# Rework of the row-maximum pass in the FoX attention: causal diagonal blocks batched four to a PSUM bank, with a matching segment table and reductions

A Trainium2 kernel in raw Bass, reviewed for correctness before it was run.

## The reference

~~~python
import jax, jax.numpy as jnp
from jax import lax
import numpy as np
D_MODEL = 1024
BATCH = 1
SEQ = 1024
DEPTH = 2
N_META = 16
HEAD_DIM = 64
N_HEADS = D_MODEL // HEAD_DIM
N_A_LAYERS = DEPTH // 2
N_B_LAYERS = DEPTH - N_A_LAYERS
DECAY_LORA = 64
ICLR_LORA = 64
VRES_LORA = 32
Q_BLOCK = 128
NORM_EPS = 1e-6
GN_EPS = 64e-5
A_IN_WIDTH = 4 * D_MODEL + DECAY_LORA + ICLR_LORA
kernel_name = "yoco_rwkv7_fox_hybrid"
def rmsnorm(x, g):
    xf = x.astype(jnp.float32)
    xf = xf * lax.rsqrt(jnp.mean(xf * xf, axis=-1, keepdims=True) + NORM_EPS)
    return xf.astype(x.dtype) * g
def token_shift(u, mu):
    prev = jnp.pad(u, ((0, 0), (1, 0), (0, 0)))[:, :-1]
    return u + mu * (prev - u)
def wkv7_scan(r, decay, k, v, kk, a):
    B, T, H, N = r.shape
    def step(S, inp):
        r_t, w_t, k_t, v_t, kk_t, a_t = inp
        sa = jnp.einsum('bhij,bhj->bhi', S, -kk_t)
        S = (S * w_t[:, :, None, :]
             + sa[..., None] * (kk_t * a_t)[:, :, None, :]
             + v_t[..., None] * k_t[:, :, None, :])
        y = jnp.einsum('bhij,bhj->bhi', S, r_t)
        return S, y
    xs = tuple(jnp.moveaxis(t.astype(jnp.float32), 1, 0) for t in (r, decay, k, v, kk, a))
    S0 = jnp.zeros((B, H, N, N), jnp.float32)
    _, ys = lax.scan(step, S0, xs)
    return jnp.moveaxis(ys, 0, 1)
def rwkv7_layer(h, v_first, norm, w_in, mu, decay_up, decay_bias, iclr_up, iclr_bias,
                vres_up, vres_bias, k_k, k_a, r_k, gn_w, gn_b, w_out):
    B, T, D = h.shape
    H, N = N_HEADS, HEAD_DIM
    xn = rmsnorm(h, norm)
    proj = token_shift(xn @ w_in, mu)
    r = proj[..., :D]
    k = proj[..., D:2 * D]
    v = proj[..., 2 * D:3 * D]
    z = proj[..., 3 * D:4 * D]
    w_lo = proj[..., 4 * D:4 * D + DECAY_LORA]
    a_lo = proj[..., 4 * D + DECAY_LORA:4 * D + DECAY_LORA + ICLR_LORA]
    w_log = -jax.nn.softplus(-(decay_bias + jnp.tanh(w_lo) @ decay_up).astype(jnp.float32)) - 0.5
    decay = jnp.exp(-jnp.exp(w_log))
    a = jax.nn.sigmoid(iclr_bias + a_lo @ iclr_up)
    if v_first is None:
        v_first = v
    else:
        vres_lo = proj[..., 4 * D + DECAY_LORA + ICLR_LORA:]
        v = v + (v_first - v) * jax.nn.sigmoid(vres_bias + vres_lo @ vres_up)
    kk = (k * k_k).reshape(B, T, H, N)
    kkf = kk.astype(jnp.float32)
    kk = (kkf / jnp.maximum(jnp.sqrt(jnp.sum(kkf * kkf, axis=-1, keepdims=True)), 1e-12)).astype(k.dtype)
    k = k * (1 + (a - 1) * k_a)
    rh = r.reshape(B, T, H, N)
    kh = k.reshape(B, T, H, N)
    vh = v.reshape(B, T, H, N)
    y = wkv7_scan(rh, decay.reshape(B, T, H, N), kh, vh, kk, a.reshape(B, T, H, N))
    mean = jnp.mean(y, axis=-1, keepdims=True)
    var = jnp.mean(jnp.square(y - mean), axis=-1, keepdims=True)
    y = ((y - mean) * lax.rsqrt(var + GN_EPS)).astype(h.dtype).reshape(B, T, D) * gn_w + gn_b
    bonus = jnp.sum(rh * kh * r_k.reshape(H, N), axis=-1, keepdims=True) * vh
    out = (y + bonus.reshape(B, T, D)) * jax.nn.silu(z)
    return h + out @ w_out, v_first
def head_rmsnorm(x, g):
    xf = x.astype(jnp.float32)
    xf = xf * lax.rsqrt(jnp.mean(xf * xf, axis=-1, keepdims=True) + NORM_EPS)
    return xf.astype(x.dtype) * g
def shared_kv(h, kv_norm, kv_w, kv_f_bias, k_norm):
    B, T, D = h.shape
    kvf = rmsnorm(h, kv_norm) @ kv_w
    k_sh = head_rmsnorm(kvf[..., :D].reshape(B, T, N_HEADS, HEAD_DIM), k_norm)
    v_sh = kvf[..., D:2 * D].reshape(B, T, N_HEADS, HEAD_DIM)
    log_f = jax.nn.log_sigmoid(kvf[..., 2 * D:].astype(jnp.float32) + kv_f_bias)
    c_all = jnp.cumsum(log_f, axis=1)
    return k_sh, v_sh, c_all
def fox_attention(q, k, v, c_all):
    B, S, H, N = q.shape
    T = k.shape[1]
    n_blk = S // Q_BLOCK
    scale = HEAD_DIM ** -0.5
    q_blk = q.reshape(B, n_blk, Q_BLOCK, H, N).transpose(1, 0, 3, 2, 4)
    cq_blk = c_all[:, N_META:].reshape(B, n_blk, Q_BLOCK, H).transpose(1, 0, 3, 2)
    kh = k.transpose(0, 2, 1, 3)
    vh = v.transpose(0, 2, 1, 3)
    ck = c_all.transpose(0, 2, 1)
    key_pos = jnp.arange(T)
    def one_block(args):
        qb, cqb, blk = args
        q_pos = N_META + blk * Q_BLOCK + jnp.arange(Q_BLOCK)
        logits = (jnp.einsum('bhqn,bhkn->bhqk', qb, kh).astype(jnp.float32) * scale
                  + cqb[..., None] - ck[:, :, None, :])
        mask = key_pos[None, :] <= q_pos[:, None]
        logits = jnp.where(mask, logits, -jnp.inf)
        p = jax.nn.softmax(logits, axis=-1)
        return jnp.einsum('bhqk,bhkn->bhqn', p.astype(vh.dtype), vh)
    out = lax.map(one_block, (q_blk, cq_blk, jnp.arange(n_blk)))
    return out.transpose(1, 0, 3, 2, 4).reshape(B, S, H, N)
def fox_layer(h, k_sh, v_sh, c_all, norm, w_in, q_norm, w_out):
    B, S, D = h.shape
    proj = rmsnorm(h, norm) @ w_in
    q = head_rmsnorm(proj[..., :D].reshape(B, S, N_HEADS, HEAD_DIM), q_norm)
    z = proj[..., D:]
    attn = fox_attention(q, k_sh, v_sh, c_all).reshape(B, S, D)
    return h + (attn * jax.nn.silu(z)) @ w_out
def setup_inputs(seed: int = 0) -> dict:
    key = jax.random.key(seed)
    ks = iter(jax.random.split(key, 40))
    D, H, NA, NB = D_MODEL, N_HEADS, N_A_LAYERS, N_B_LAYERS
    def nrm(shape, scale):
        return scale * jax.random.normal(next(ks), shape, jnp.float32)
    def unif(shape):
        return jax.random.uniform(next(ks), shape, jnp.float32, 0.05, 0.95)
    return {
        "x": nrm((BATCH, SEQ, D), 1.0),
        "meta_tokens": nrm((N_META, D), 1.0),
        "a_norm": 1.0 + nrm((NA, D), 0.1),
        "a_w_in": nrm((NA, D, A_IN_WIDTH), D ** -0.5),
        "a_shift_mu": unif((NA, A_IN_WIDTH)),
        "a_vres_down": nrm((NA - 1, D, VRES_LORA), D ** -0.5),
        "a_vres_mu": unif((NA - 1, VRES_LORA)),
        "a_vres_up": nrm((NA - 1, VRES_LORA, D), VRES_LORA ** -0.5),
        "a_vres_bias": 0.5 + nrm((NA - 1, D), 0.1),
        "a_decay_up": nrm((NA, DECAY_LORA, D), 0.5 * DECAY_LORA ** -0.5),
        "a_decay_bias": -0.5 + nrm((NA, D), 0.5),
        "a_iclr_up": nrm((NA, ICLR_LORA, D), ICLR_LORA ** -0.5),
        "a_iclr_bias": nrm((NA, D), 0.1),
        "a_k_k": 0.85 + nrm((NA, D), 0.05),
        "a_k_a": 1.0 + nrm((NA, D), 0.05),
        "a_r_k": nrm((NA, D), 0.1),
        "a_gn_w": 1.0 + nrm((NA, D), 0.1),
        "a_gn_b": nrm((NA, D), 0.02),
        "a_w_out": nrm((NA, D, D), 0.5 * D ** -0.5),
        "kv_norm": 1.0 + nrm((D,), 0.1),
        "kv_w": nrm((D, 2 * D + H), D ** -0.5),
        "kv_f_bias": 3.0 + nrm((H,), 0.5),
        "k_norm": 1.0 + nrm((HEAD_DIM,), 0.1),
        "b_norm": 1.0 + nrm((NB, D), 0.1),
        "b_w_in": nrm((NB, D, 2 * D), D ** -0.5),
        "b_q_norm": 1.0 + nrm((NB, HEAD_DIM), 0.1),
        "b_w_out": nrm((NB, D, D), 0.5 * D ** -0.5),
    }
def reference(x, meta_tokens, a_norm, a_w_in, a_shift_mu, a_vres_down, a_vres_mu, a_vres_up,
              a_vres_bias, a_decay_up, a_decay_bias, a_iclr_up, a_iclr_bias, a_k_k, a_k_a, a_r_k,
              a_gn_w, a_gn_b, a_w_out, kv_norm, kv_w, kv_f_bias, k_norm, b_norm, b_w_in,
              b_q_norm, b_w_out):
    B = x.shape[0]
    meta = jnp.broadcast_to(meta_tokens.astype(x.dtype)[None], (B, N_META, D_MODEL))
    h = jnp.concatenate([meta, x], axis=1)
    v_first = None
    k_sh = v_sh = c_all = None
    for layer in range(DEPTH):
        if layer < N_A_LAYERS:
            l = layer
            if l == 0:
                w_in, mu, vres_up, vres_bias = a_w_in[0], a_shift_mu[0], None, None
            else:
                w_in = jnp.concatenate([a_w_in[l], a_vres_down[l - 1]], axis=1)
                mu = jnp.concatenate([a_shift_mu[l], a_vres_mu[l - 1]], axis=0)
                vres_up, vres_bias = a_vres_up[l - 1], a_vres_bias[l - 1]
            h, v_first = rwkv7_layer(h, v_first, a_norm[l], w_in, mu, a_decay_up[l], a_decay_bias[l],
                                     a_iclr_up[l], a_iclr_bias[l], vres_up, vres_bias, a_k_k[l],
                                     a_k_a[l], a_r_k[l], a_gn_w[l], a_gn_b[l], a_w_out[l])
            if layer == N_A_LAYERS - 1:
                k_sh, v_sh, c_all = shared_kv(h, kv_norm, kv_w, kv_f_bias, k_norm)
                h = h[:, N_META:]
        else:
            j = layer - N_A_LAYERS
            h = fox_layer(h, k_sh, v_sh, c_all, b_norm[j], b_w_in[j], b_q_norm[j], b_w_out[j])
    return h
_drawn_inputs = setup_inputs
def setup_inputs(seed=0):
    import zlib
    import numpy as np
    out = dict(_drawn_inputs(seed))
    spreads = {}
    factors = {'meta_tokens': 3.75,
     'a_decay_up': 3.6,
     'a_iclr_bias': 5.31,
     'a_k_k': 8.0,
     'a_k_a': 4.152,
     'a_gn_b': 8.0,
     'kv_norm': 4.775,
     'kv_f_bias': 2.835,
     'k_norm': 8.0,
     'b_norm': 4.862,
     'b_q_norm': 7.581}
    for name, (base, spread) in spreads.items():
        noise = np.random.default_rng([zlib.crc32(name.encode()), seed]).standard_normal(out[name].shape)
        drawn = base * np.exp(spread * noise) if base else spread * noise
        out[name] = __import__('jax').numpy.asarray(drawn.astype(out[name].dtype))
    for name, factor in factors.items():
        out[name] = (out[name] * factor).astype(out[name].dtype)
    return out
~~~

## The kernel before

This version passed the check below.

Parts that the change does not touch are left out, as marked.

~~~python
from contextlib import ExitStack
import numpy as np
import concourse.bass as bass
from concourse import mybir
F32 = mybir.dt.float32
F32R = mybir.dt.float32r
BF16 = mybir.dt.bfloat16
ALU = mybir.AluOpType
ACT = mybir.ActivationFunctionType
AX = mybir.AxisListType
P = 128
D = 1024
SEQ = 1024
META = 16
T = SEQ + META
HD = 64
H = D // HD
KO = D // P
SEG = 348
TP = 3 * SEG
CH = 64
NT = 9
OFF = NT * P - T
TW = OFF + TP
LORA = 64
A_COLS = 4 * D + 2 * LORA
RMS_EPS = 1e-6
GN_EPS = 64e-5
KK_FLOOR = 1e-12
C_DECAY = float(np.exp(-0.5)) / 2
LN_SCALE = 2.0 ** 20
MASKED = -1e30
SCALE = HD ** -0.5
(Q_MUR, Q_MUK, Q_MUV, Q_MUZ, Q_DB, Q_IB, Q_KK, Q_KA, Q_RK, Q_GW, Q_GB,
 Q_NR, Q_NK, Q_NV, Q_NZ, Q_HDB, Q_HIB, Q_NKA) = range(18)
NQ = 18
ROW_LORA, ROW_AN, ROW_KVN, ROW_BN, ROW_KN, ROW_QN, NROWS = 88, 89, 97, 105, 113, 114, 115
C_LORA = NQ * KO
C_AN, C_KVN, C_BN, C_KN, C_QN, C_NLORA = (C_LORA + 1, C_LORA + 9, C_LORA + 17, C_LORA + 25,
                                          C_LORA + 26, C_LORA + 27)
NCOLS = C_LORA + 28
# ... lines 42 to 197 left out
def build(nc, x, meta, rows, w_in, up, w_out, kv_w, f_bias, b_w_in, b_w_out, ident_d, masks_d, levels_d,
          causal_d, out):
    ctx = ExitStack()
    with ctx:
        def sb(name, shape, dt=F32):
            return ctx.enter_context(nc.sbuf_tensor(name, shape, dt))
        S = Signals(lambda name: ctx.enter_context(nc.semaphore(name)))
        X_LOADED = (S.x_loaded0, S.x_loaded1, S.x_loaded2, S.x_loaded3)
        W_LOADED = (S.w_loaded0, S.w_loaded1)
        O_LOADED, FIN_STORED = (S.o_loaded0, S.o_loaded1), (S.fin_stored0, S.fin_stored1)
        XT_LOADED = (S.xt_loaded0, S.xt_loaded1)
        P_DONE, P_MASKED = (S.p_done0, S.p_done1), (S.p_masked0, S.p_masked1)
        X_DONE, X_COPIED = (S.x_done0, S.x_done1), (S.x_copied0, S.x_copied1)
        H_LOADED, C_ROWS = (S.h_loaded0, S.h_loaded1), (S.c_rows0, S.c_rows1)
        xt_scr = nc.dram_tensor("xt_scr", (P, KO * TP), F32, kind="Internal").ap()
        oa_scr = nc.dram_tensor("oa_scr", (KO, P, TP), F32, kind="Internal").ap()
        ob_scr = nc.dram_tensor("ob_scr", (KO, P, SEQ), F32, kind="Internal").ap()
        c_scr = nc.dram_tensor("c_scr", (H, 2, TP), F32, kind="Internal").ap()
        ident = sb("ident", [P, P])
        identb = sb("identb", [P, P], BF16)
        identf = sb("identf", [P, CH])
        head_ones = sb("head_ones", [P, P])
# ... lines 220 to 222 left out
        levels = sb("levels", [P, 6 * CH])
        causal = sb("causal", [P, 2 * P], BF16)
        params = sb("params", [P, NCOLS])
        pp = sb("pp", [P, NQ])
        cst = sb("cst", [P, 4])
        fb_in = sb("fb_in", [P, 1])
        EPS_RMS, EPS_GN, LN_BACK = (cst[:, i:i + 1] for i in range(3))
# ... lines 230 to 235 left out
        ARENA = 24288
        with nc.sbuf_tensor("arena", [P, ARENA], F32) as arena:
            pass
        ka = [sb(f"ka{e}", [P, TP], F32R) for e in range(2)]
        qa = [sb(f"qa{e}", [P, TP], F32R) for e in range(2)]
        kb2 = [sb(f"kb2{e}", [P, TP], F32R) for e in range(2)]
        qb2 = [sb(f"qb2{e}", [P, TP], F32R) for e in range(2)]
        qc2 = [sb(f"qc2{e}", [P, TP], F32R) for e in range(2)]
        EXTRA = slice(HD, HD + 3)
        ARENA_B = 13848
        arena_b = sb("arena_b", [P, ARENA_B])
        chi, clo = (a[:, 2:4, :, :].rearrange("p s k c -> p (s k c)")[:, 0:TP] for a in (wh, wl))
        ps = ctx.enter_context(nc.psum_tensor("ps", [P, 8, 512], F32))
# ... lines 249 to 261 left out
        dump, row_stat = [carve(D), carve(D)], carve(NT)
        diag = [carve(P if t else META) for t in range(NT)]
        prow = carve(P)
        causal_f = carve(2 * P)
        at[0] = 0
        SEG_T = [(0, META + 2 * P)] + [(META + i * P, META + (i + 2) * P) for i in (2, 4, 6)]
        NSEG, SW = len(SEG_T), META + 2 * P
# ... lines 269 to 297 left out
        mcol = carve_b(KO)
        mpart = carve_b(3 * KO)
        at[0] = 6 * TP
        f_in = carve_b(TP)
# ... lines 302 to 308 left out
        G = [ps[:, 0:3, 0:SEG], ps[:, 3:6, 0:SEG]]
        GO = [ps[:, 1:4, 0:SEG], ps[:, 4:7, 0:SEG]]
        H_SUM = [ps[:, b, 0:SEG] for b in (0, 7, 4)]
        def seg3(a):
            return a.rearrange("p (c t) -> p c t", c=3)
        def param(c, n=1):
            return params[:, c:c + n]
        def q(i):
            return pp[:, i:i + 1]
        def piece(c):
            return slice(c * SEG, (c + 1) * SEG)
        def f32(a):
            return a.bitcast(F32)
        TILE_TOK = [META] + [P] * KO
        TILE_AT = [0] + [META + P * i for i in range(KO)]
        STATS = ((0, 4), (4, NT))
        PARTS_X = [(0, 4), (4, 7), (7, NT)]
        PART_T = [(TILE_AT[a], TILE_AT[b - 1] + TILE_TOK[b - 1]) for a, b in PARTS_X]
        N_XN = len(PARTS_X) * KO
        N_XL = N_XN // 2
        tmp_x = [sq2[i // 2][:, (i % 2) * TP // 2:(i % 2 + 1) * TP // 2] for i in range(4)]
        N_A = 1
        N_AO = N_A + 4 * KO
        N_F = N_AO + KO
        N_B = N_F + 1
        N_BO = N_B + 4 * KO
        A_ORDER = [Q_MUK, Q_MUV, Q_MUR, Q_MUZ]
        UNITS = [(qb_, kt) for qb_ in range(2) for kt in range(4 * qb_ + 5)]
        NU = len(UNITS)
        def unit(w):
            qb_, kt = UNITS[w]
            q0 = max(qb_ * 512, kt * P - META)
            n_q = qb_ * 512 + 512 - q0
            off = META + q0 - kt * P
            return min(P, T - kt * P), q0, n_q, off, max(0, min(P - off, n_q))
        KSEG = [(t, i, 512 * i, min(512 * i + 512, META + (t + 1) * P)) for t in range(KO)
                for i in range(-(-(META + (t + 1) * P) // 512))]
        NS = len(KSEG)
        L_VROW1, L_K, L_SK, L_Q, L_SQ, L_V, L_VROW0, L_Z = 0, 2, 5, 8, 11, 14, 17, 19
        NCH = 22
        B_G, B_SM, B_ST, B_PV = (0, 1), (2, 3), (4, 5), (6, 7)
        FIRST_CHUNKS = [L_K, L_K + 1, L_K + 2, L_Q, L_SK, L_SK + 1, L_SK + 2, L_Q + 1, L_Q + 2, L_V, L_SQ, L_SQ + 1,
                        L_SQ + 2, L_V + 1, L_V + 2, L_VROW0, L_VROW0 + 1, L_Z, L_Z + 1, L_Z + 2]
        def proj_bank(p, j, i):
            if p < 0 and j < 3:
                return ((0, 1, 2), (B_G[0], B_G[1], B_G[0]), (B_ST[0], B_G[1], B_G[0]))[j][i]
            return B_G[((L_K, L_Q, L_V, L_Z)[j] + i) % 2]
        def chunk(p, local):
            if p < 0:
                return FIRST_CHUNKS.index(local)
            return NCH * p + NCH - 2 + local
        GROUPS = [(0, 1), (2, 3), (4,), (5, 6), (7, 8), (9, 10), (11, 12), (13,)]
        def sumsq_bank(p, i, n_):
            return B_SM[i] if i < 2 else B_ST[1] if p < 0 else B_G[n_ % 2]
        M_FIRST = 8
        F_SLOT, F_LOW = 2, 32
        def proj(j, i, *between):
            return [("proj", j, i, 0), *between, ("proj", j, i, 1)]
        def order(e, more):
            maxima = iter([("smax", 1 - e, i) for i in range(NS)])
            def m(n):
                return [next(maxima) for _ in range(n)]
            fill = [[] for _ in GROUPS]
            if e == 0:
                fill[0] = [("vrow", 1, 0), ("vrow", 1, 1), ("stackk", 1), ("stackq", 1)]
                if more:
                    fill[1] = proj(0, 0)
                    fill[2] = m(2) + proj(0, 1, *m(2))
                    fill[3] = m(2) + proj(0, 2, *m(2))
                    fill[4] = ([("sumsq", 0, i) for i in range(3)] + [("den", 1), ("rsq", 0)] + proj(1, 0, *m(2)) + m(1))
# ... lines 379 to 415 left out
        def first_round():
            def of(j):
                return sum([proj(j, i) for i in range(3)], [])
            z, maxima = of(3), [("smax", 0, i) for i in range(NS)]
            steps = (of(0) + [("forget",)] + proj(1, 0) + [("sumsq", 0, i) for i in range(3)]
                     + [("rsq", 0), ("norm", 0)] + proj(1, 1) + [("forgotten",)] + proj(1, 2) + [("stackk", 0)]
# ... lines 422 to 426 left out
        FIRST_LEVEL, LATE_LEVEL, LAST_LEVEL = 2, 4, 5
        B_SY, B_R, B_P, B_M, B_GA = 0, (1, 2), 3, (4, 5), (6, 7)
        B_P_PAIR = (B_R[1], B_P)
        X_, XT_ = 0, 1
        M_N, M_NT = 0, 1
        x_banks = ps[:, B_M[0]:B_M[1] + 1, :].rearrange("p b c -> p (b c)")
        S_COLS, Y_AT, META_AT = slice(0, CH), 4 * CH, 6 * CH
        HALVES = (slice(0, CH), slice(CH, P))
        A_BA, A_BR, A_KA, A_KR = (slice(i * CH, (i + 1) * CH) for i in range(4))
        R_A, R_B, R_K, R_V, R_Q = range(5)
        AFTER_A = 3 * 4 * KO
# ... lines 438 to 441 left out
        def blocks(s_):
            return [(2 * j + e, j, e) for j, _ in tiles(s_) for e in range(2)]
        def a_banks(part):
            return B_P_PAIR if part == (0,) else B_M
        def p_cols(x, n=1):
            return slice(x * CH, (x + n) * CH)
# ... lines 448 to 451 left out
        def local_cols(u):
            c0 = (u if u < 3 else 2 - u % 2) * P
            return slice(c0, c0 + P)
        def tiles_before(p, s_):
            return NT * p + (2 * s_ + 1 if s_ else 0)
# ... lines 457 to 464 left out
        PARTS = ((0, 3), (3, 6), (6, KO))
        FRONT_IN = [[("decay",), ("k", 0)],
# ... lines 467 to 472 left out
        FRONT_ONLY = ([("low",)] + FRONT_IN[0] + FRONT_IN[1] + [("first", 2, 0), ("first", 2, 1)] + FRONT_IN[2]
                      + [("first", 3, 0), ("first", 3, 1)] + sum(FRONT_IN[3:5], []) + FRONT_IN[5][:2] + [("rsqrt",)]
                      + FRONT_IN[5][2:] + FRONT_IN[6])
        EARLY = [[], [("n1",)], [("n2",), ("q",)], [("p", 2)], [("x", 2)], [("p", 3)], [("x", 3)]]
        LATE = [[("p", 4)], [("x", 4)], [("p", 5)], [("x", 5)], [], [("wu",)], [("mm",)]]
        BOTH = [[], [("n1x4",)], [("n2qp5",)], [("p2x5",)], [], [("p3wu",)], []]
        CHAIN = [[("chain", 1)], [("chain", 2)], [("chain", 3)], [("y",)], [], [], []]
# ... lines 480 to 513 left out
        Y_PARTS = ((0, SEG_T[1][1]), SEG_T[2], SEG_T[3])
# ... lines 515 to 559 left out
        def _(sp_):
# ... lines 561 to 564 left out
            sync.dma_start(prow[0:NROWS, :], rows).then_inc(S.consts_loaded, 16)
            sync.dma_start(xrow[0][0:META, :], meta).then_inc(X_LOADED[0], 16)
            for t in range(2, NT, 2):
                if t >= 4:
                    sync.wait_ge(X_LOADED[t % 4], 16 * (t // 4))
                sync.dma_start(xrow[t], x[(t - 1) * P:t * P, :]).then_inc(X_LOADED[t % 4], 16)
            def load_w(n, src, slot, wait):
                if wait is not None:
                    sync.wait_ge(S.w_lo, wait)
                    if not isinstance(wait, int):
# ... lines 575 to 624 left out
            def load_h(m):
                if m >= 2:
                    sync.wait_ge(S.fin_sum, m - 1)
                sync.dma_start(hres[m % 2], xt_scr[:, m * TP + META:m * TP + T]).then_inc(H_LOADED[m % 2], 16)
            load_h(0)
            load_h(1)
# ... lines 631 to 642 left out
        def _(pool):
# ... lines 644 to 665 left out
            def round_pool(p, s_, steps):
# ... lines 667 to 671 left out
                for st_ in steps:
# ... lines 673 to 694 left out
                    elif kind == "amat" and st_[1] == (1, 2):
                        n_j, nb, xs = len(tiles(s_)), len(blocks(s_)), xs2[s_ % 2]
                        pool.wait_ge(S.ab_masked, 5 * p + s_ + 2)
                        pool.tensor_tensor(xs[:, XT_, 0:nb, :].rearrange("p (j e) t -> p e j t", e=2),
                                           am2[s_ % 2][:, :, 0:n_j, A_BA],
                                           levels[:, M_NT * CH:(M_NT + 1) * CH].unsqueeze(1).unsqueeze(1)
                                           .to_broadcast([P, 2, n_j, CH]), ALU.mult).then_inc(S.n_ready, 1)
                        pool.wait_ge(S.n_masked, NSEG * p + s_ + 1)
                        pool.tensor_tensor(pm2[0][:, 0:nb, :], xs[:, X_, 0:nb, :],
# ... lines 704 to 776 left out
            for e in range(2):
                pool.memset(f32(qc2[e][HD:HD + 1, :]), 0.0).then_inc(S.setup_bp, 1)
            pool.wait_ge(S.setup_bp, 8)
            scale_b(0, 3)
# ... lines 781 to 825 left out
        def _(act):
            def split_hi(slot, loaded, scaled, hi_free, width=P, slot_hi=None):
# ... lines 828 to 831 left out
                if hi_free is not None:
                    act.wait_ge(S.proj_done, hi_free + AFTER_A)
                act.activation(wh[:, slot if slot_hi is None else slot_hi, :, 0:width], wr[:, slot, :, 0:width], ACT.Copy).then_inc(S.w_hi, 1)
            def normalise():
                for c in range(3):
# ... lines 837 to 1100 left out
            def round_act(p, steps, c_next):
                first = p < 0
                for st_ in steps:
# ... lines 1104 to 1179 left out
                    elif kind == "stackk":
# ... lines 1181 to 1183 left out
                        if first:
                            act.wait_ge(S.setup_bp, 8)
                            act.wait_ge(S.c_stored, 32)
                        act.dma_start(f32(kb2[e][HD + 1:HD + 3, :]), c_next[e]).then_inc(C_ROWS[e], 16)
                        act.wait_ge(S.hn_full, 2 * q_ + 1)
                        act.activation(ka[e][d, :], kb[d, :], ACT.Copy).then_inc(S.st_hi, 1)
# ... lines 1190 to 1262 left out
        def _(dve):
# ... lines 1264 to 1304 left out
            dve.wait_ge(S.consts_loaded, 96)
            dve.tensor_copy(causal[:, :], causal_f).then_inc(S.setup_dve, 1)
            dve.tensor_copy(identb[:, :], ident[:, :]).then_inc(S.setup_dve, 1)
            dve.tensor_tensor(identf[:, :], ident[:, 0:CH], ident[:, CH:], ALU.add).then_inc(S.setup_dve, 1)
            dve.memset(h_t[:, :, T:TP], 0.0).then_inc(S.x_evac, 1)
# ... lines 1310 to 1356 left out
            dve.memset(reset[0][:, 0:1], 0.0).then_inc(S.setup_dve, 1)
            dve.memset(reset[0][:, META::CH], 0.0).then_inc(S.setup_dve, 1)
            dve.memset(reset[1][:, ::CH], 0.0).then_inc(S.setup_dve, 1)
            dve.memset(ar[:, :, 0:OFF], 0.0).then_inc(S.setup_dve, 1)
# ... lines 1361 to 1395 left out
            def round_dve_a(p, s_, steps):
# ... lines 1397 to 1413 left out
                for st_ in steps:
# ... lines 1415 to 1433 left out
                    elif kind == "low":
                        if s1 == 0:
                            src = param(0, NQ * KO).rearrange("p (q k) -> p q k", k=KO)
                            if q_:
                                dve.wait_ge(S.gn_params, q_)
                            dve.tensor_copy(pp[:, :].unsqueeze(2), src[:, :, q_:q_ + 1]).then_inc(S.pair_params, 1)
                    elif kind == "decay":
                        dve.wait_ge(S.dec_tanh, F + 1)
# ... lines 1442 to 1493 left out
                    elif kind in ("amat", "amask"):
# ... lines 1495 to 1503 left out
                        if kind == "amat":
                            mask(0, CH).then_inc(S.ab_masked, 1)
                            if not j0:
                                n_j, nb = len(tiles(s_)), len(blocks(s_))
                                dve.wait_ge(S.n_done, n0 + 1)
                                dve.tensor_tensor(xs2[s_ % 2][:, X_, 0:nb, :].rearrange("p (j e) t -> p e j t", e=2),
                                                  ps[:, B_R[0]:B_R[1] + 1, 0:n_j * CH]
                                                  .rearrange("p e (j t) -> p e j t", t=CH),
                                                  levels[:, M_N * CH:(M_N + 1) * CH].unsqueeze(1).unsqueeze(1)
                                                  .to_broadcast([P, 2, n_j, CH]), ALU.mult).then_inc(S.n_masked, 1)
                        else:
                            mask(CH, 4 * CH).then_inc(S.ar_masked, 1)
# ... lines 1516 to 1547 left out
                    elif kind == "mm":
# ... lines 1549 to 1553 left out
                        dve.tensor_tensor(mt.rearrange("p (j c) t -> p j c t", j=2), got[:, :, :, 0, :],
                                          identf[:, :].unsqueeze(1).unsqueeze(1).to_broadcast([P, 2, 2, CH]), ALU.add)\
                            .then_inc(S.mt_ready, 1)
                        if su == 0:
                            dve.tensor_scalar(st[:, 0, :], ps[:, B_P, META_AT + CH:META_AT + 2 * CH], pc[:, 1:2], None,
                                              ALU.mult)
                        dve.tensor_tensor(nd.rearrange("p (j c) t -> p j c t", j=2), got[:, :, :, 3, :],
                                          pc[:, 4 * su + 2:4 * su + 6].rearrange("p (j c) -> p j c", j=2).unsqueeze(3)
                                          .to_broadcast([P, 2, 2, CH]), ALU.mult).then_inc(S.nd_ready, 1)
                        r_ = ar[:, 1, c0:c0 + 2 * P].rearrange("p (j c t) -> p j c t", j=2, c=2)
                        dve.tensor_tensor(r_, got[:, :, :, 1, :], r_, ALU.add).then_inc(S.rp_ready, 1)
                    elif kind == "chain":
# ... lines 1566 to 1573 left out
                    elif kind == "y":
                        m0 = META + 2 * P * unit_back(p, s_, 2)[1]
                        dve.wait_ge(S.y_done, n2 + 1)
                        dve.wait_ge(S.y0_ready, n2 + 1)
                        dve.tensor_tensor(y_t[:, m0:m0 + 2 * P], ps[:, B_SY, Y_AT:Y_AT + 2 * P], y_t[:, m0:m0 + 2 * P],
                                          ALU.add).then_inc(S.y_added, 1)
                    elif kind == "gn3":
# ... lines 1581 to 1642 left out
            def round_dve(p, steps):
                for st_ in steps:
# ... lines 1645 to 1655 left out
                    elif kind == "forget":
                        dve.wait_ge(S.f_step, 2)
                        dve.wait_ge(S.f_act, 1)
                        dve.tensor_scalar(f_in[0:H, :], f_in[0:H, :], 0.0, None, ALU.min).then_inc(S.f_step, 1)
                        dve.memset(vflat[0][:, :, HD:], 1.0).then_inc(S.setup_b, 1)
                        dve.memset(vflat[1][:, :, 0:HD], 1.0).then_inc(S.setup_b, 1)
                        dve.memset(f_b[0:H, :], 1.0).then_inc(S.setup_b, 1)
                        dve.memset(mpart, MASKED).then_inc(S.setup_b, 1)
                        dve.wait_ge(S.setup_b, 4)
                        dve.wait_ge(S.f_step, 3)
# ... lines 1666 to 1672 left out
                    elif kind == "forgotten":
                        dve.wait_ge(S.f_act, 4)
                        dve.tensor_tensor(clo[0:H, :], f_b[0:H, :], f32(chi[0:H, :]), ALU.subtract).then_inc(S.f_step, 1)
                        dve.wait_ge(S.f_step, 7)
                    elif kind == "norm":
                        j = st_[1]
                        dve.wait_ge(S.hn_rstd, 2 * p + 3 + j)
                        dve.scalar_tensor_tensor((kb, qb)[j], (kb, qb)[j], param((C_KN, C_QN)[j]), brs, ALU.mult,
                                                 ALU.mult).then_inc(S.hn_full, 1)
                    elif kind == "stackk":
                        e = st_[1]
                        q_ = p + 1 - e
                        d, o = slice(e * HD, (e + 1) * HD), slice((1 - e) * HD, (2 - e) * HD)
                        dve.wait_ge(S.st_hi, 4 * q_ + 2 * e + 1)
                        dve.tensor_tensor(ka[e][o, :], kb[d, :], f32(ka[e][d, :]), ALU.subtract).then_inc(S.stacked, 1)
                        dve.tensor_copy(kb2[e][0:HD, :], f32(ka[e][d, :])).then_inc(S.stacked, 1)
                    elif kind == "stackq":
                        e = st_[1]
                        q_ = p + 1 - e
                        d, o = slice(e * HD, (e + 1) * HD), slice((1 - e) * HD, (2 - e) * HD)
                        dve.wait_ge(S.st_hi, 4 * q_ + 2 * e + 2)
                        dve.tensor_copy(qc2[e][0:HD, :], f32(qa[e][d, :])).then_inc(S.stacked, 1)
                        dve.tensor_copy(qa[e][o, :], f32(qa[e][d, :])).then_inc(S.stacked, 1)
                        dve.tensor_tensor(qb2[e][0:HD, :], qb[d, :], f32(qa[e][d, :]), ALU.subtract)\
                            .then_inc(S.stacked, 1)
                    elif kind == "gate":
                        dve.wait_ge(S.bz_tanh, p + 1)
                        dve.scalar_tensor_tensor(zg, zg, 1.0, zb, ALU.add, ALU.mult).then_inc(S.bz_gate, 1)
                    elif kind == "smax":
                        e, i = st_[1:]
                        base = NS * (2 * (p + 1 - e) + e)
                        t, part, k0, k1 = KSEG[i]
                        dve.wait_ge(S.smax_done, base + i + 1)
                        dve.tensor_reduce(mpart[:, 3 * t + part:3 * t + part + 1], ps[:, B_SM[i % 2], 0:k1 - k0],
                                          AX.X, ALU.max).then_inc(S.smax, 1)
                        if i == NS - 1:
                            dve.wait_ge(S.smax, base + NS)
                            dve.tensor_reduce(mcol, mpart.rearrange("p (t i) -> p t i", i=3), AX.X, ALU.max)\
                                .then_inc(S.mcol_ready, 1)
                            dve.wait_ge(S.mcol_ready, 2 * (p + 1 - e) + e + 1)
                    elif kind == "weighted":
                        e, g = st_[1:]
                        w = GROUPS[g][-1]
                        qb_, kt = UNITS[w]
                        if kt == 4 * qb_ + 4:
                            b, c = head(e), slice(qb_ * 512, (qb_ + 1) * 512)
                            if qb_ == 0:
                                dve.wait_ge(S.ob_free, max(2 * p + e, 1))
                            dve.wait_ge(S.pv_done, NU * (2 * p + e) + w + 1)
                            dve.tensor_copy(ob[b, c], ps[b, B_PV[qb_], :]).then_inc(S.pv_free, 1)
                    elif kind == "gated":
                        b, q_ = head(st_[1]), p - st_[1]
                        n_ = 2 * q_ + st_[1]
                        if n_ >= 0:
                            dve.wait_ge(S.d_recip, n_ + 1)
                            dve.wait_ge(S.pv_free, 2 * n_ + 2)
                            dve.scalar_tensor_tensor(ob[b, :], ob[b, :], 0.5, den[b, :], ALU.mult, ALU.mult)\
                                .then_inc(S.o_scaled, 1)
                            dve.wait_ge(S.o_scaled, n_ + 1)
                            dve.wait_ge(S.bz_gate, q_ + 1)
                            dve.tensor_tensor(ob[b, :], ob[b, :], zg[b, META:T], ALU.mult).then_inc(S.o_gated, 1)
            round_dve(-1, first_round())
            split_lo(N_B % 2, N_B + 4)
            for p in range(KO):
                round_dve(p, order(0, p < KO - 1))
                round_dve(p, order(1, p < KO - 1))
            round_dve(KO, [("gated", 1)])
            split_row(3, KO - 1)
# ... lines 1741 to 1750 left out
        def _(pe):
# ... lines 1752 to 1766 left out
            def spread(c):
                a, b = PARTS_X[c]
                pe.wait_ge(S.x_diag, 4 if c == 0 else NT)
                for t in range(a, b):
                    n, t0 = TILE_TOK[t], TILE_AT[t] - TILE_AT[a]
                    mm = pe.matmul(ps[:, 4 + c, t0:t0 + n], all_ones[0:n, :], diag[t][0:n, 0:n], start=True, stop=True,
                                   skip_group_check=True)
                mm.then_inc(S.h_sumsq, 1)
            pe.wait_ge(S.setup_dve, 8)
# ... lines 1776 to 1802 left out
            def round_pe_a(p, s_, steps):
# ... lines 1804 to 1815 left out
                p_even, p_odd = (ps[:, b, 0:n + 2 if s1 else n] for b in B_GA)
                def product(j, bank, part):
                    if part == 0:
                        pe.wait_ge(S.w_lo, 4 * q_ + N_A + j + 2)
                    t = slice(t0 - 2 if s1 else t0, t1)
                    for k in range(*PARTS[part]):
                        pe.matmul(bank, wh[:, j, k, :], xh[:, k, t], start=(k == 0), stop=False)
                        pe.matmul(bank, wl[:, j, k, :], xh[:, k, t], start=False, stop=False)
                        mm = pe.matmul(bank, wh[:, j, k, :], xl[:, k, t], start=False, stop=(k == KO - 1))
                    if part == 2:
                        mm.then_inc(S.proj_done, 1)
                def n1_ready():
# ... lines 1828 to 1930 left out
                for st_ in steps:
# ... lines 1932 to 2010 left out
                    elif kind == "tr":
# ... lines 2012 to 2018 left out
                        for i, (j, u) in enumerate(these):
# ... lines 2020 to 2022 left out
                            pe.matmul(ps[:, B_R[i], R_V * P:(R_V + 1) * P], v_t[:, lc], centre, start=True, stop=True,
                                      skip_group_check=True).then_inc(S.tr_done, 1)
                    elif kind == "n1":
                        n1_ready()
# ... lines 2027 to 2181 left out
                    elif kind == "y":
                        pp_, u_ = unit_back(p, s_, 2)
                        pe.wait_ge(S.s_ready, 15 * pp_ + min(4 * u_ + 4, 15))
                        pe.wait_ge(S.rp_ready, n2 + 1)
                        pe.sem_inc(S.begun, 1)
                        for i in range(4):
                            c0 = (2 * u_ + 1) * P + i * CH
                            for e in range(2):
                                mm = pe.matmul(ps[head(e), B_SY, Y_AT + i * CH:Y_AT + (i + 1) * CH],
                                               st[head(e), (4 * u_ + i) % 8, :], ar[head(e), 1, c0:c0 + CH], start=True,
                                               stop=True, skip_group_check=True)
                        mm.then_inc(S.y_done, 1)
                    elif kind == "ao":
# ... lines 2195 to 2250 left out
            for k in range(KO):
                first, last = k == 0, k == KO - 1
                w_f, w_k, w_kl = wh[:, F_SLOT, k, 0:F_LOW + H], wh[:, N_B % 2, k, :], wl[:, N_B % 2, k, :]
                for i in range(3):
# ... lines 2255 to 2258 left out
                    pe.matmul(G[N_F % 2][0:F_LOW + H, i, :], w_f, xh[:, k, piece(i)], start=first, stop=last,
                              skip_group_check=True)
                    pe.matmul(G[0][:, i, :], w_k, xh[:, k, piece(i)], start=first, stop=False)
                for i in range(3):
                    pe.matmul(G[0][:, i, :], w_kl, xh[:, k, piece(i)], start=False, stop=False)
                pe.wait_ge(S.x_lo, N_XL + KO + k + 1)
                for i in range(3):
                    mm = pe.matmul(G[N_F % 2][0:H, i, :], w_f[:, 0:H], xl[:, k, piece(i)], start=False, stop=last,
                                   skip_group_check=True)
                if last:
                    mm.then_inc(S.proj_done, 1)
# ... lines 2270 to 2273 left out
            def round_pe(p, steps):
                first = p < 0
                for st_ in steps:
# ... lines 2277 to 2279 left out
                    if kind in ("proj", "sumsq", "vrow"):
                        j, i = st_[1:3]
                        local = {"proj": (L_K, L_Q, L_V, L_Z), "sumsq": (L_SK, L_SQ), "vrow": (L_VROW0, L_VROW1)}[kind][j] + i
                        bank = ps[:, sumsq_bank(p, i, local) if kind == "sumsq" else proj_bank(p, j, i) if kind == "proj"
                                  else B_G[local % 2], :]
                        if first and kind == "proj" and j < 3:
# ... lines 2286 to 2290 left out
                    if kind == "proj":
# ... lines 2292 to 2296 left out
                        for k in range(4 * half, 4 * half + 4):
                            pe.matmul(bank[:, 0:SEG], wh[:, slot, k, :], xh[:, k, t], start=(k == 0), stop=False)
                            pe.matmul(bank[:, 0:SEG], wl[:, slot, k, :], xh[:, k, t], start=False, stop=False)
                            mm = pe.matmul(bank[:, 0:SEG], wh[:, slot, k, :], xl[:, k, t], start=False,
                                           stop=(k == KO - 1))
                        if half:
                            mm.then_inc(S.b_done, 1)
                    elif kind == "sumsq":
                        if i == 0:
                            pe.wait_ge(S.hn_sq, 2 * p + 3 + j)
                            if not first and j == 0:
                                pe.wait_ge(S.smax, NS * (2 * p + 1) + M_FIRST)
                            elif not first:
                                pe.wait_ge(S.m_row, 4 * p + 4)
                            elif j == 0:
                                pe.wait_ge(S.f_step, 2)
                        pe.matmul(bank[:, 0:SEG], head_ones[:, :], bsq[:, i * SEG:(i + 1) * SEG], start=True, stop=True)\
                            .then_inc(S.b_done, 1)
                    elif kind == "vrow":
                        d = slice(j * HD, (j + 1) * HD)
                        if i == 0:
                            pe.wait_ge(S.b_evac, chunk(p - j, L_V + 2) + 1)
                        pe.sem_inc(S.begun, 1)
                        for t in range(7) if i == 0 else range(7, NT):
                            n_k, c0 = min(P, T - t * P), (t - 7 * i) * HD
                            mm = pe.transpose(bank[0:n_k, c0:c0 + HD], vb[d, t * P:t * P + n_k], ident[d, d])
                        mm.then_inc(S.b_done, 1)
                    elif kind == "smax":
                        e, i = st_[1:]
                        q_ = p + 1 - e
                        base = NS * (2 * q_ + e)
                        t, _, k0, k1 = KSEG[i]
                        bank = ps[:, B_SM[i % 2], :]
                        if i == 0:
                            pe.wait_ge(S.stacked, 10 * q_ + 5 * e + 3)
                            pe.wait_ge(C_ROWS[e], 16 * q_ + 16)
                            if not first:
                                pe.wait_ge(S.m_row, 4 * q_ + 2 * e)
                        elif i >= 2:
                            pe.wait_ge(S.smax, base + i - 1)
                        if e == 0 and i == 0:
                            pe.wait_ge(S.b_evac, chunk(p, L_SQ) + 2)
                        elif e == 1 and i == M_FIRST and p < KO - 1:
                            pe.wait_ge(S.b_evac, chunk(p, L_SK) + 2)
                        m0 = META + t * P
                        mm = pe.matmul(bank[:, 0:k1 - k0], qc2[e][0:HD + 3, m0:m0 + P], kb2[e][0:HD + 3, k0:k1],
                                       start=True, stop=(k1 <= m0), skip_group_check=True)
                        if k1 > m0:
                            c0 = max(m0, k0)
                            mm = pe.matmul(bank[:, c0 - k0:k1 - k0], identb[:, :], causal[:, P + c0 - m0:P + k1 - m0],
                                           start=False, stop=True, skip_group_check=True)
                        mm.then_inc(S.smax_done, 1)
                    elif kind == "maxrow":
                        e = st_[1]
                        pe.wait_ge(S.mcol_ready, 2 * (p + 1 - e) + e + 1)
                        for a in range(2):
                            for t in range(4):
                                mm = pe.transpose(ps[0:1, B_SM[a], t * P:(t + 1) * P], mcol[:, 4 * a + t:4 * a + t + 1],
                                                  ident[:, :])
                            mm.then_inc(S.m_row_done, 1)
                    elif kind == "scores":
                        e, g = st_[1:]
                        n0 = NU * (2 * p + e) + GROUPS[g][0]
                        if g == 0:
                            pe.wait_ge(S.m_row, 4 * p + 2 * e + 2)
                            pe.wait_ge(S.stacked, 10 * p + 5 * e + 5)
                        if n0:
                            pe.wait_ge(S.p_exp, n0)
                        for i, w in enumerate(GROUPS[g]):
                            n_k, q0, n_q, off, n_diag = unit(w)
                            kt = UNITS[w][1]
                            o = ps[0:n_k, B_ST[i], 0:n_q]
                            ks, qs_ = slice(kt * P, kt * P + n_k), slice(META + q0, META + q0 + n_q)
                            pe.matmul(o, ka[e][:, ks], qa[e][:, qs_], start=True, stop=False, skip_group_check=True)
                            mm = pe.matmul(o, kb2[e][0:HD + 3, ks], qb2[e][0:HD + 3, qs_], start=False,
                                           stop=(n_diag == 0), skip_group_check=True)
                            if n_diag:
                                mm = pe.matmul(ps[0:n_k, B_ST[i], 0:n_diag], identb[:, 0:n_k],
                                               causal[:, off:off + n_diag], start=False, stop=True, skip_group_check=True)
                            mm.then_inc(S.st_done, 1)
                    elif kind == "bo":
                        m, k = st_[1:]
                        if k == 0:
                            pe.wait_ge(S.w_lo, N_BO + m + 2)
                            if m:
# ... lines 2382 to 2386 left out
                    elif kind == "weighted":
                        e, g = st_[1:]
                        for w in GROUPS[g]:
# ... lines 2390 to 2398 left out
                            pe.matmul(ps[:, B_PV[qb_], q0 - 512 * qb_:512], vflat[e][0:n_k, kt, :],
                                      pt[n_ % 4][0:n_k, 0:n_q], start=(kt == 0), stop=(kt == 4 * qb_ + 4),
                                      skip_group_check=True).then_inc(S.pv_done, 1)
            round_pe(-1, first_round())
            for p in range(KO):
# ... lines 2404 to 2431 left out
def kernel(**inputs):
# ... lines 2433 to 2435 left out
    rows = np.concatenate(
# ... lines 2437 to 2439 left out
        + [a["a_shift_mu"][0][4 * D:].reshape(1, P), a["a_norm"][0].reshape(-1, P),
           a["kv_norm"].reshape(-1, P), a["b_norm"][0].reshape(-1, P),
           np.tile(a["k_norm"], 2)[None], np.tile(a["b_q_norm"][0], 2)[None]], axis=0)
# ... lines 2443 to 2445 left out
    masks = np.tile(np.concatenate([strict, upto, strict, upto], axis=1), (2, 1)).astype(np.float32)
# ... lines 2447 to 2449 left out
    for b in (4, 8, 16, 32):
        t, s = i[:, None] // b, i[None, :] // b
        lev.append((t // 2 == s // 2) & (t == s + 1))
    levels = np.concatenate([np.tile(m[:CH, :CH], (2, 1)) for m in lev], axis=1).astype(np.float32)
    ident = np.eye(P, dtype=np.float32)
    causal = np.concatenate([np.where(i[:, None] > i[None, :], MASKED, 0.0),
                             np.where(i[:, None] < i[None, :], MASKED, 0.0)], axis=1).astype(np.float32)
    arrays = {
# ... lines 2458 to 2460 left out
        "b_w_out": a["b_w_out"][0], "ident_d": ident, "masks_d": masks, "levels_d": levels,
        "causal_d": causal,
    }
    nc = bacc.Bacc("TRN2", target_bir_lowering=False, num_devices=1)
    feeds, aps = {}, {}
    for name, v in arrays.items():
        v = np.ascontiguousarray(v)
        feeds[f"in_{name}"] = v
        aps[name] = nc.dram_tensor(f"in_{name}", v.shape, mybir.dt.from_np(v.dtype), kind="ExternalInput").ap()
    aps["out"] = nc.dram_tensor("out_0", (SEQ, D), F32, kind="ExternalOutput").ap()
# ... lines 2471 to 2474 left out
~~~

## The change

The pass that finds each query row's largest logit used to append a separate causal-mask matmul to every segment that crossed the diagonal. The new segment table separates the eight 128x128 diagonal blocks from the unmasked key ranges. Four diagonal blocks share one 512-column bank, one broadcast identity matmul adds the causal mask to all four, and one reduction writes four partial maxima. The segment count and the semaphore protocol stay as they were, with fewer mask matmuls.

~~~diff
--- before.py
+++ after.py
@@ -340,10 +340,13 @@
             q0 = max(qb_ * 512, kt * P - META)
             n_q = qb_ * 512 + 512 - q0
             off = META + q0 - kt * P
             return min(P, T - kt * P), q0, n_q, off, max(0, min(P - off, n_q))
-        KSEG = [(t, i, 512 * i, min(512 * i + 512, META + (t + 1) * P)) for t in range(KO)
-                for i in range(-(-(META + (t + 1) * P) // 512))]
+        KSEG = []
+        for a in range(2):
+            KSEG.append((4 * a, 2, None, None))
+            KSEG += [(t, i, 512 * i, min(512 * i + 512, META + t * P)) for t in range(4 * a, 4 * a + 4)
+                     for i in range(-(-(META + t * P) // 512))]
         NS = len(KSEG)
         L_VROW1, L_K, L_SK, L_Q, L_SQ, L_V, L_VROW0, L_Z = 0, 2, 5, 8, 11, 14, 17, 19
         NCH = 22
         B_G, B_SM, B_ST, B_PV = (0, 1), (2, 3), (4, 5), (6, 7)
@@ -1702,10 +1705,15 @@
                         e, i = st_[1:]
                         base = NS * (2 * (p + 1 - e) + e)
                         t, part, k0, k1 = KSEG[i]
                         dve.wait_ge(S.smax_done, base + i + 1)
-                        dve.tensor_reduce(mpart[:, 3 * t + part:3 * t + part + 1], ps[:, B_SM[i % 2], 0:k1 - k0],
-                                          AX.X, ALU.max).then_inc(S.smax, 1)
+                        if k0 is None:
+                            dve.tensor_reduce(mpart.rearrange("p (t i) -> p t i", i=3)[:, t:t + 4, part],
+                                              ps[:, B_SM[i % 2], :].rearrange("p (j c) -> p j c", j=4),
+                                              AX.X, ALU.max).then_inc(S.smax, 1)
+                        else:
+                            dve.tensor_reduce(mpart[:, 3 * t + part:3 * t + part + 1], ps[:, B_SM[i % 2], 0:k1 - k0],
+                                              AX.X, ALU.max).then_inc(S.smax, 1)
                         if i == NS - 1:
                             dve.wait_ge(S.smax, base + NS)
                             dve.tensor_reduce(mcol, mpart.rearrange("p (t i) -> p t i", i=3), AX.X, ALU.max)\
                                 .then_inc(S.mcol_ready, 1)
@@ -2337,15 +2345,20 @@
                         if e == 0 and i == 0:
                             pe.wait_ge(S.b_evac, chunk(p, L_SQ) + 2)
                         elif e == 1 and i == M_FIRST and p < KO - 1:
                             pe.wait_ge(S.b_evac, chunk(p, L_SK) + 2)
-                        m0 = META + t * P
-                        mm = pe.matmul(bank[:, 0:k1 - k0], qc2[e][0:HD + 3, m0:m0 + P], kb2[e][0:HD + 3, k0:k1],
-                                       start=True, stop=(k1 <= m0), skip_group_check=True)
-                        if k1 > m0:
-                            c0 = max(m0, k0)
-                            mm = pe.matmul(bank[:, c0 - k0:k1 - k0], identb[:, :], causal[:, P + c0 - m0:P + k1 - m0],
+                        if k0 is None:
+                            for j in range(4):
+                                d = slice(META + (t + j) * P, META + (t + j + 1) * P)
+                                pe.matmul(bank[:, j * P:(j + 1) * P], qc2[e][0:HD + 3, d], kb2[e][0:HD + 3, d],
+                                          start=True, stop=False, skip_group_check=True)
+                            mm = pe.matmul(bank.rearrange("p (j c) -> p j c", j=4), identb[:, :],
+                                           causal[:, P:].unsqueeze(1).to_broadcast([P, 4, P]),
                                            start=False, stop=True, skip_group_check=True)
+                        else:
+                            m0 = META + t * P
+                            mm = pe.matmul(bank[:, 0:k1 - k0], qc2[e][0:HD + 3, m0:m0 + P], kb2[e][0:HD + 3, k0:k1],
+                                           start=True, stop=True, skip_group_check=True)
                         mm.then_inc(S.smax_done, 1)
                     elif kind == "maxrow":
                         e = st_[1]
                         pe.wait_ge(S.mcol_ready, 2 * (p + 1 - e) + e + 1)
~~~

## The check

The check is the build for the chip, then a run in the instruction-level simulator with its race detector on. The run must end, and the outputs must be finite and agree with the reference within bounds. The ways it can end:

A. it passes
B. a data race: two accesses to the same memory (SBUF, PSUM or DRAM) that nothing orders, a PSUM bank conflict among them
C. a semaphore race: a wait that different increments can meet, or an increment or clear that is not ordered with a wait and can change what the wait sees
D. deadlock or hang: instructions wait on each other for ever, whether the build finds the cycle, the simulator stops, or the run times out
E. NaN or inf turns up in an output or on the way
F. wrong values: finite, but they differ from the reference by more than the check allows
G. a read of memory that was never written or still holds another tile's data, or an access out of bounds
H. the build refuses the kernel: no space, an operand or instruction that the hardware rules do not allow, or a check of the builder such as low-precision accumulation
I. the chip stops the program with an error

## The review, before the run

**Segment table and counts.** The old table has 1+1+1+2+2+2+2+3 = 14 entries. The new one has (1+4) + (1+8) = 14. `NS` is unchanged, so `base`, `S.smax`, `S.smax_done` and the `M_FIRST = 8` thresholds keep their values. Each entry still does one `then_inc` on PE and one on DVE. Safe.

**Coverage.** Off-diagonal ranges end at `META + t * P` and the diagonal covers the next 128 keys, so every causal key is seen once. Tiles 0–3 use parts 0 and 2; part 1 keeps the `MASKED` memset. Tiles 4–7 use parts 0, 1 and 2. Safe.

**Bank reuse.** `B_SM[i % 2]` still waits on `S.smax` at `base + i - 1` for `i >= 2`. Entry 0 keeps its waits on `S.stacked`, `C_ROWS` and `S.m_row`. DVE reads only after `smax_done`, which is attached to the last matmul of the group. No race found.

**Operands read early.** A diagonal entry reads 512 query columns at once. The `stacked` count of +3 already covers the whole `qc2` copy and both K copies. Safe.

**Shapes.** The reduction maps [128, 4, 128] to a stride-3 [128, 4] view, the same form as the existing `mcol` reduction. The mask matmul writes 4x128 = 512 fp32 columns, one bank, from a zero-step moving operand. `causal[:, P:]` is the half the old code used when `c0 == m0`. Strided `mpart` writes name distinct columns. Safe.

**PSUM accumulation: the place of least trust.** The new loop issues four matmuls into disjoint columns of one bank, each with `start=True, stop=False`. One matmul with `start=False` then covers all 512 columns.

The Trainium skill's PSUM page says that a start matmul clears the written-bits of the whole 2 KiB bank over the quadrants it touches, not only those of its own columns. It then sets the bits of its own output columns. All four outputs span all 128 partitions, so all quadrants are involved. Bit state after each step:

- j=0: columns 0–127 set.
- j=1: bank cleared, columns 128–255 set.
- j=2: bank cleared, columns 256–383 set.
- j=3: bank cleared, only columns 384–511 set.

The mask matmul therefore accumulates on columns 384–511 and overwrites columns 0–383 with the bare mask, 0 or -1e30. For tiles 0, 1, 2, 4, 5 and 6 the diagonal partial maximum becomes exactly 0. Only tiles 3 and 7 are right. The old code had one start per bank followed by accumulation, so it was sound. `skip_group_check=True` keeps the group check from objecting.

**Does a wrong maximum matter?** Softmax is shift-invariant, so finite damage could cancel. The row maximum is the only stabiliser visible, so the size of the error decides.

- `k_norm` is scaled by 8 and `b_q_norm` by 7.581. The scaled dot product has a standard deviation near 8 · 7.6 · 8 / 8 ≈ 61.
- In tile 0 the stabiliser becomes max(0, maximum over the 16 meta keys), typically about 105.
- The diagonal block holds up to 128 further keys, and its true maximum is about 140–155.
- The gap averages about 40 with a spread near 40. fp32 exp overflows past about 88.7, so roughly one row in ten of 128 rows x 16 heads overflows.

Those entries of `pt` become inf. The ones columns of `vflat` make the denominator inf, and its reciprocal is 0. The product in `gated`, `ob * 0.5 * den`, is then inf · 0 = NaN. The output projection spreads that over whole token rows.

A finite wrong answer would need the overflow to saturate somewhere. A pass would need a simulator that clears bits only on the written columns.

Waits and increments are unchanged, so a hang is unlikely. A build refusal could come only from the 3-D matmul output or the broadcast operand, and both look legal.

Chances: A 7%, B 2%, C 1%, D 1%, E 77%, F 8%, G 1%, H 2%, I 1%.

Forecast: E.

## The result

The version produced NaN or inf.

~~~text
NonfiniteError: dt.float32@ps_set+2048:[[4096, 128], [1, 512]]_acted has 19 nonfinite elements, 0.02899169921875%
~~~

## The repair

A later version passed the same check. Against the failing version:

~~~diff
--- before.py
+++ after.py
@@ -2344,19 +2344,19 @@
                             pe.wait_ge(S.smax, base + i - 1)
                         if e == 0 and i == 0:
                             pe.wait_ge(S.b_evac, chunk(p, L_SQ) + 2)
                         elif e == 1 and i == M_FIRST and p < KO - 1:
                             pe.wait_ge(S.b_evac, chunk(p, L_SK) + 2)
                         if k0 is None:
                             for j in range(4):
                                 d = slice(META + (t + j) * P, META + (t + j + 1) * P)
                                 pe.matmul(bank[:, j * P:(j + 1) * P], qc2[e][0:HD + 3, d], kb2[e][0:HD + 3, d],
-                                          start=True, stop=False, skip_group_check=True)
+                                          start=(j == 0), stop=False, skip_group_check=True)
                             mm = pe.matmul(bank.rearrange("p (j c) -> p j c", j=4), identb[:, :],
                                            causal[:, P:].unsqueeze(1).to_broadcast([P, 4, P]),
                                            start=False, stop=True, skip_group_check=True)
                         else:
                             m0 = META + t * P
                             mm = pe.matmul(bank[:, 0:k1 - k0], qc2[e][0:HD + 3, m0:m0 + P], kb2[e][0:HD + 3, k0:k1],
                                            start=True, stop=True, skip_group_check=True)
                         mm.then_inc(S.smax_done, 1)
                     elif kind == "maxrow":
~~~

## Why

The fault is in the new diagonal branch of `smax` on the tensor engine. Four matmuls fill disjoint 128-column quarters of one bank, `bank[:, j * P:(j + 1) * P]`, and each carries `start=True, stop=False`. A fifth matmul then adds `causal[:, P:]` over all 512 columns with `start=False`.

A start matmul clears the written-bits of its whole bank on the quadrants it writes, and then sets only its own columns. All four outputs span 128 partitions, so every quadrant is involved. After `j = 3` only columns 384–511 still have their bits set. The scores of the first three blocks remain as data with their bits clear.

The mask matmul therefore adds on columns 384–511 and overwrites columns 0–383 with the bare mask. That mask is 0 on and below the diagonal and `MASKED` above it. `tensor_reduce` then finds a maximum of exactly 0 for query tiles 0, 1, 2, 4, 5 and 6. Tiles 3 and 7 are correct.

`mcol` takes the maximum over the three parts, so these rows keep only the off-diagonal maximum or 0. Any diagonal logit that exceeds this by more than about 88.7 overflows an fp32 exp.

The message fits this.
- `ps` is `[P, 8, 512]`, so offset 2048 is bank 4, which is `B_ST[0]`. Of the bank-4 uses printed above, only `scores` is 512 columns wide.
- `_acted` reads as the output of an activation on it. 19 of 128 x 512 = 65536 elements is 0.02899 per cent, the figure printed.
- By `GROUPS` and `unit`, the full-width units in that bank are 0, 5, 7 and 9.
- Units 5 and 7 hold keys 0–127 and 256–383 against query tiles 4–7. All these keys lie in the off-diagonal ranges, so their maxima were taken correctly.
- Unit 0 holds most of query tile 0's diagonal block, and unit 9 most of tile 4's. Both tiles lost their diagonal maximum, so the message fits one of these two. Unit 0 is issued first within a head.

The repair changes one argument, `start=True` to `start=(j == 0)`. Block 0 clears the bank and sets columns 0–127. Blocks 1 to 3 meet clear bits, so they overwrite whatever the bank held before and set their own columns. The mask matmul then finds all 512 bits set and accumulates everywhere.

This is a cure and does not merely silence the check: the maxima become the true ones, and the later version passed the comparison with the reference. No other line differs. The segment table, the strided reduction, the broadcast mask operand and all waits and increments stayed as they were and have nothing to do with the failure.

The failure and the repair together also show that in this simulator a start clears bits beyond the columns it writes. If a start cleared only the columns it writes, the failing version would already have been correct.

Three things are not settled. The message does not say which head or which of units 0 and 9 it was. The activation code is among the lines left out, so that it computes an exp of logits minus the maximum is inferred from `p_exp`, `scores` and `maxrow`. The size of the logits was never printed, so the overflow distance is an estimate.

## On a chip

It would do harm on a chip too. The Trainium skill's PSUM page reports, from trn2 measurements, that a second start in the same bank and quadrant makes the first group's next accumulating matmul overwrite its partial sum, and that no error is raised. The row maxima would be wrong in the same way, and some logits would drive the exp past the fp32 range. What the chip's exp returns there, and so whether the result would hold inf, NaN or finite wrong values, was not run on a chip.

## The review in hindsight

The review was right, in cause and in letter. The deciding step was writing out the bit state after each of the four starts, which ended in "j=3: bank cleared, only columns 384–511 set".

The second step mattered as much. A wrong maximum cancels in a softmax as long as the exps neither overflow nor underflow away, so F or even A was open. The review used the scales of `k_norm` and `b_q_norm` to put the standard deviation near 61 and compared the lost gap with 88.7. If the score tile in the message is unit 0, its 19 nonfinite elements are of the order that "roughly one row in ten" suggests for tile 0's 128 rows, though elements are not rows.

It followed the damage further than the run did. It described inf in `pt`, then `inf · 0 = NaN` in `gated`; the simulator's message names an activation's output, so the NaN in `gated` was not reached. The letter is the same.

## What to carry to other kernels

When several matmuls are packed into one PSUM bank and a later one accumulates over them, write down the written-bits of the whole bank after each start. In this packing the start belongs to the first matmul issued in that bank and its quadrants; the later ones, on disjoint columns, then find clear bits and overwrite. A start on each does harm where a later matmul still has to accumulate onto columns whose bits another start has cleared in between. When the damaged value is a softmax maximum, work out from the input scales whether the exp can overflow before counting on shift invariance.
